# A change to a kernel

A Trainium2 kernel in Tile. Each change is traced through the code before it is run; then its result is given, and at the end why.

## The inputs

From the reference program:

~~~python
D_MODEL = 2048
BATCH = 1
SEQ = 1024
DEPTH = 1
D_MIX = D_MODEL
D_BRANCH = D_MIX // 4
RWKV_HEAD = 64
RWKV_HEADS = D_BRANCH // RWKV_HEAD
RWKV_LORA_W = 64
RWKV_LORA_A = 64
RWKV_GN_EPS = 64e-5
ATT_HEAD = 64
ATT_Q_HEADS = D_BRANCH // ATT_HEAD
ATT_KV_HEADS = 2
ATT_GROUP = ATT_Q_HEADS // ATT_KV_HEADS
WINDOW = 128
ATT_BLOCK = WINDOW
NEG_INF = -1e30
POOL_WINDOWS = (2, 4, 8, 16)
POOL_GROUPS = len(POOL_WINDOWS)
POOL_CH = D_BRANCH // POOL_GROUPS
SGU_CHUNK = 128
SGU_GROUPS = 4
SGU_CH = D_BRANCH // SGU_GROUPS
LN_EPS = 1e-5
NORM_EPS = 1e-6
A_COLS = 3 * D_BRANCH + RWKV_LORA_W + RWKV_LORA_A
B_COLS = D_BRANCH + 2 * ATT_KV_HEADS * ATT_HEAD
C_COLS = D_BRANCH
D_COLS = 2 * D_BRANCH
G_COLS = D_MIX
D_IN = A_COLS + B_COLS + C_COLS + D_COLS + G_COLS
SPLITS = (A_COLS, A_COLS + B_COLS, A_COLS + B_COLS + C_COLS, A_COLS + B_COLS + C_COLS + D_COLS)
kernel_name = 'hybrid_parallel_rwkv7_swa_pool_sgu'
_first_inputs = setup_inputs
~~~

The reference program's inputs, by name, type and shape:

~~~text
x: float32 [1, 1024, 2048]
pre_norm_w: float32 [1, 2048]
post_norm_w: float32 [1, 2048]
w_in: float32 [1, 2048, 6016]
shift_mu: float32 [1, 1664]
rwkv_w0: float32 [1, 512]
rwkv_w_up: float32 [1, 64, 512]
rwkv_a0: float32 [1, 512]
rwkv_a_up: float32 [1, 64, 512]
rwkv_k_k: float32 [1, 512]
rwkv_k_a: float32 [1, 512]
rwkv_r_k: float32 [1, 8, 64]
rwkv_ln_w: float32 [1, 512]
rwkv_ln_b: float32 [1, 512]
attn_sinks: float32 [1, 8]
pool_w: float32 [1, 4, 128, 128]
pool_scale: float32 [1, 512]
sgu_norm_w: float32 [1, 512]
sgu_w: float32 [1, 4, 128, 128]
sgu_b: float32 [1, 4, 128]
w_out: float32 [1, 2048, 2048]
~~~

## The kernel

This version passes the check below. Parts that the changes do not touch are left out, as marked.

~~~python
import math
from contextlib import ExitStack
import numpy as np
import concourse.bass as bass
import concourse.tile as tile
from concourse import mybir
F32 = mybir.dt.float32
F32R = mybir.dt.float32r
I32 = mybir.dt.int32
AF = mybir.ActivationFunctionType
ALU = mybir.AluOpType
AX = mybir.AxisListType
PSUM = bass.MemoryType.PSUM
DRAM = bass.MemoryType.DRAM
P = 128
D = 2048
KT = D // P
T = 512
NHALF = 2
MT = 47
HD = 64
C = 64
NC = T // C
NHP = 4
WIN = 128
DECAY = math.exp(-0.5)
GN_EPS = 64e-5
LN_EPS = 1e-5
RMS_EPS = 1e-6
HALF = (slice(0, 64), slice(64, 128))
PERIOD = 10
DMA_STEPS = 4
EARLY = 4
YB = 4
CSTEP = C * C + C
BLOCKS = 2 * NC * CSTEP
VECS = ["shift_mu", "rwkv_w0", "rwkv_a0", "rwkv_k_k", "rwkv_k_a", "rwkv_r_k", "rwkv_ln_w", "rwkv_ln_b",
        "pool_scale", "sgu_norm_w", "pre_norm_w"]
VCOLS = [13, 4, 4, 4, 4, 4, 4, 4, 4, 4, 16]
POOL_W = (2, 4, 8, 16)
SHAPES = [("ident", P), ("bones", P), ("mki", P), ("m32", C), ("dist", 2 * WIN), ("rcnt", 64), ("triu", P)]
class Layer:
    def __init__(self, tc, es, A, out):
        self.tc, self.nc, self.A, self.out = tc, tc.nc, A, out
        self.n = 0
        self.ahead = {}
        def pool(name, bufs, **kw):
            return es.enter_context(tc.tile_pool(name=name, bufs=bufs, **kw))
        self.cp = pool("const", 1)
        self.gp = pool("gen", 78)
        self.wrp = pool("wraw", 3)
        self.whp = pool("whi", 3)
        self.wlp = pool("wlo", 3)
        self.sm = pool("small", 4)
        self.fp = pool("fsub", 1)
        self.dp = pool("scratch", 2, space=DRAM)
        self.dpc = pool("blocks", 1, space=DRAM)
        self.ps_pj = pool("ps_pj", 2, space=PSUM)
        self.ps_pr = pool("ps_pr", 2, space=PSUM)
        self.ps_ch = pool("ps_ch", 1, space=PSUM)
        self.ps_y = pool("ps_y", 1, space=PSUM)
        self.ps_ot = pool("ps_ot", 2, space=PSUM)
        warm = self.tile(self.sm, [P, 1], "warm")
        self.nc.vector.memset(warm, 0.0)
        self.nc.scalar.activation(out=warm, in_=warm, func=AF.Square)
        self.constants()
    def tile(self, pl, shape, tag, dt=F32):
        self.n += 1
        return pl.tile(list(shape), dt, tag=tag, name=f"{tag}{self.n}")
    def g(self, shape=(P, T), dt=F32):
        return self.tile(self.gp, shape, "g", dt)
    def ps(self, pl, shape=(P, T)):
        return self.tile(pl, shape, pl.name)
    def const(self, name, shape, src=None, queue=None, dt=F32):
        t = self.cp.tile(list(shape), dt, name=name)
        if src is not None:
            (queue or self.nc.gpsimd).dma_start(out=t, in_=src)
        return t
    def constants(self):
        nc, A = self.nc, self.A
        self.sv = self.const("sv", [P, sum(VCOLS)], A["vecs"], nc.scalar)
        off = 0
        v = {}
        for name, n in zip(VECS, VCOLS):
            v[name] = self.sv[:, off:off + n]
            off += n
# ... lines 87 to 100 left out
        self.omm = drv[:, 0:13]
        nc.vector.tensor_scalar(out=self.omm, in0=v["shift_mu"], scalar1=-1.0, scalar2=1.0, op0=ALU.mult, op1=ALU.add)
        dv = [drv[:, 13 + 4 * i:17 + 4 * i] for i in range(6)]
        self.w0h, self.a0h, self.nkk, self.hkk, self.hka, self.omh = dv
        for o, i, m in ((self.w0h, "rwkv_w0", 0.5), (self.a0h, "rwkv_a0", 0.5), (self.nkk, "rwkv_k_k", -1.0),
                        (self.hkk, "rwkv_k_k", 0.5), (self.hka, "rwkv_k_a", 0.5)):
            nc.vector.tensor_scalar(out=o, in0=v[i], scalar1=m, scalar2=None, op0=ALU.mult)
        nc.vector.tensor_scalar(out=self.omh, in0=self.hka, scalar1=-1.0, scalar2=1.0, op0=ALU.mult, op1=ALU.add)
        self.carry = self.const("carry", [P, 13])
        self.state = self.const("state", [P, 4, HD])
        self.pcarry = self.const("pcarry", [P, 4, 16])
        for t in (self.carry, self.state, self.pcarry):
            nc.gpsimd.memset(t, 0.0)
        self.dram_t = [[self.dpc.tile([BLOCKS], F32, name=f"dt{i}{j}") for j in range(2)] for i in range(2)]
        self.dram_o = self.dpc.tile([4, 4, P, T], F32, name="dram_o")
        self.t16 = self.const("t16", [64, 16, 16], A["eye16"])
        self.kprev = [self.const(f"kprev{i}", [P, WIN]) for i in range(2)]
        self.vprev = self.const("vprev", [P, P])
    def rsqrt(self, x, n, scale, eps):
        v_ = self.nc.vector
        v = self.tile(self.sm, [P, n], "nv")
        v_.tensor_scalar(out=v, in0=x, scalar1=scale, scalar2=eps, op0=ALU.mult, op1=ALU.add)
        y = self.tile(self.sm, [P, n], "ny")
        v_.tensor_scalar(out=y.bitcast(I32), in0=v.bitcast(I32), scalar1=1, scalar2=None, op0=ALU.logical_shift_right)
        v_.tensor_scalar(out=y.bitcast(I32), in0=y.bitcast(I32), scalar1=-1, scalar2=0x5F3759DF,
                         op0=ALU.mult, op1=ALU.add)
        for _ in range(3):
            a = self.tile(self.sm, [P, n], "na")
            v_.tensor_tensor(out=a, in0=y, in1=y, op=ALU.mult)
            v_.scalar_tensor_tensor(out=a, in0=a, scalar=-0.5, in1=v, op0=ALU.mult, op1=ALU.mult)
            y2 = self.tile(self.sm, [P, n], "ny")
            v_.scalar_tensor_tensor(out=y2, in0=a, scalar=1.5, in1=y, op0=ALU.add, op1=ALU.mult)
            y = y2
        return y
    def split(self, raw, hi, lo):
        self.nc.scalar.copy(out=hi, in_=raw)
        self.nc.vector.tensor_tensor(out=lo, in0=raw, in1=hi.bitcast(F32), op=ALU.subtract)
    def x_load(self, hf, k):
        x = self.g()
        (self.nc.gpsimd if hf else self.nc.sync).dma_start(out=x, in_=self.A["xT"][hf, :, k * T:(k + 1) * T])
        return x
    def x_square(self, k, x, accs):
        nc = self.nc
        i = k % len(accs)
        if k < len(accs):
            nc.scalar.activation(out=accs[i], in_=x, func=AF.Square)
            return
        sq = self.g()
        nc.scalar.activation(out=sq, in_=x, func=AF.Square)
        (nc.vector if i else nc.gpsimd).tensor_tensor(out=accs[i], in0=accs[i], in1=sq, op=ALU.add)
    def x_rstd(self, hf, accs):
        nc = self.nc
        p = self.ps(self.ps_ot)
        for j in range(4):
            for i, acc in enumerate(accs):
                nc.tensor.matmul(p[:, j:j + 1], acc[:, j * P:(j + 1) * P], self.ones, start=i == 0,
                                 stop=i == len(accs) - 1)
        rs = self.rsqrt(p[:, 0:4], 4, 1.0 / D, RMS_EPS)
        yield
        p = self.ps(self.ps_ot)
        for j in range(4):
            nc.tensor.matmul(p[:, j * P:(j + 1) * P], rs[:, j:j + 1].to_broadcast([P, P]), self.ident, start=True, stop=True)
        self.rstd[hf] = self.g()
        nc.scalar.copy(out=self.rstd[hf], in_=p)
    def first_half(self):
        nc = self.nc
        self.h, self.rstd = [], [None] * NHALF
        xs = []
        for k in range(KT):
            if k in (0, 4):
                self.ahead[12, k // 4] = self.w_load(12, k // 4)
            with self.tc.high_priority():
                xs.append(self.x_load(0, k))
        for k in range(KT):
            with self.tc.high_priority():
                hi, lo = self.g(dt=F32R), self.g(dt=F32R)
                w = self.v["pre_norm_w"][:, k:k + 1]
                nc.scalar.activation(out=hi, in_=xs[k], func=AF.Copy, scale=w)
                nc.vector.scalar_tensor_tensor(out=lo, in0=xs[k], scalar=w, in1=hi.bitcast(F32),
                                               op0=ALU.mult, op1=ALU.subtract)
            self.h.append((hi, lo))
        accs = [self.g(), self.g()]
        for k in range(KT):
            self.x_square(k, xs[k], accs)
        rstd = self.x_rstd(0, accs)
        for m, pl in ((12, self.ps_pj), (0, self.ps_pj), (4, self.ps_pr), (8, self.ps_pr)):
            self.ahead[m] = self.proj(m, pl)
            if m == 4:
                for _ in rstd:
                    pass
    def x_stats(self, hf):
        accs, xs = [self.g()], []
        for k in range(KT + 4):
            if k < KT:
                xs.append(self.x_load(hf, k))
            if k >= 4:
                self.x_square(k - 4, xs.pop(0), accs)
            if k % 2:
                yield
        yield from self.x_rstd(hf, accs)
    def second_half(self):
        nc = self.nc
        h, xs = [], []
        for k in range(KT + 2):
            if k < KT:
                xs.append(self.x_load(1, k))
            if k >= 2:
                x, hi, lo = xs.pop(0), self.g(dt=F32R), self.g(dt=F32R)
                nc.vector.scalar_tensor_tensor(out=x, in0=x, scalar=self.v["pre_norm_w"][:, k - 2:k - 1], in1=self.rstd[1],
                                               op0=ALU.mult, op1=ALU.mult)
                self.split(x, hi, lo)
                h.append((hi, lo))
            yield
        self.h = h
    def w_load(self, m, half):
        with self.tc.high_priority():
            raw = self.tile(self.wrp, [P, 2, T], "wr")
            self.nc.sync.dma_start(out=raw.rearrange("p a b -> p (a b)"),
                                   in_=self.A["w_in"][m, :, half * 1024:(half + 1) * 1024])
        return raw
    def proj(self, m, pl=None):
        nc = self.nc
        p = self.ps(pl or self.ps_pj)
        for half in range(2):
            raw = self.ahead.pop((m, half), None) or self.w_load(m, half)
            for q in range(2):
                with self.tc.high_priority():
                    hi = self.tile(self.whp, [P, 4, P], "wh", F32R)
                    lo = self.tile(self.wlp, [P, 4, P], "wl", F32R)
                    self.split(raw[:, q], hi.rearrange("p a b -> p (a b)"), lo.rearrange("p a b -> p (a b)"))
                for kk in range(4):
                    k = half * 8 + q * 4 + kk
                    hh, hl = self.h[k]
                    nc.tensor.matmul(p, hi[:, kk], hh, start=k == 0, stop=False)
                    nc.tensor.matmul(p, hi[:, kk], hl, start=False, stop=False)
                    nc.tensor.matmul(p, lo[:, kk], hh, start=False, stop=k == KT - 1)
        return p
    def gate(self, j, branch):
        nc = self.nc
        pg = yield 31 + j
        th = self.g()
        nc.scalar.activation(out=th, in_=pg, func=AF.Tanh, scale=0.5)
        nc.vector.scalar_tensor_tensor(out=th, in0=th, scalar=1.0, in1=pg, op0=ALU.add, op1=ALU.mult)
        nc.vector.scalar_tensor_tensor(out=th, in0=th, scalar=0.5, in1=branch, op0=ALU.mult, op1=ALU.mult)
        self.y[j] = th
    def shift(self, pz, m, out):
        nc = self.nc
        mu = self.v["shift_mu"][:, m:m + 1]
        t1 = self.g()
        nc.scalar.activation(out=t1, in_=pz, func=AF.Identity, scale=self.omm[:, m:m + 1])
        nc.vector.scalar_tensor_tensor(out=out[:, 1:T], in0=pz[:, 0:T - 1], scalar=mu, in1=t1[:, 1:T],
                                       op0=ALU.mult, op1=ALU.add)
        nc.vector.scalar_tensor_tensor(out=out[:, 0:1], in0=self.carry[:, m:m + 1], scalar=mu, in1=t1[:, 0:1],
                                       op0=ALU.mult, op1=ALU.add)
        nc.vector.tensor_copy(out=self.carry[:, m:m + 1], in_=pz[:, T - 1:T])
    def lora_in(self):
        nc = self.nc
        lo = self.g()
        self.shift((yield 12), 12, lo)
        self.wup = self.g()
        nc.sync.dma_start(out=self.wup, in_=self.A["wup"])
        self.lt = self.g()
        nc.scalar.activation(out=self.lt[0:64], in_=lo[0:64], func=AF.Tanh)
        nc.vector.tensor_copy(out=self.lt[64:128], in_=lo[64:128])
    def head_rows(self, d, h):
        d = d[h * NC * CSTEP:(h + 1) * NC * CSTEP].rearrange("(c r) -> c r", r=CSTEP)[:, 0:C * C]
        return d.rearrange("c (s t) -> s c t", t=C)
    def diagonal(self, d):
        d = d.rearrange("(i r) -> i r", r=CSTEP // 4)[:, 0:16 * C]
        return d.rearrange("i (s t) -> i s t", t=C)[:, :, 0:16]
    def rwkv_prep(self, hp):
        nc, H = self.nc, HALF
# ... lines 273 to 278 left out
        yield
        pw = self.ps(self.ps_pr)
        nc.tensor.matmul(pw, self.wup[0:64, hp * P:hp * P + P], self.lt[0:64, :], start=True, stop=True)
        pa = self.ps(self.ps_pr)
        nc.tensor.matmul(pa, self.wup[64:128, hp * P:hp * P + P], self.lt[64:128, :], start=True, stop=True)
        lw = self.g()
        nc.scalar.activation(out=lw, in_=pw, func=AF.Tanh, scale=0.5, bias=col(self.w0h))
        tha = self.g()
        nc.scalar.activation(out=tha, in_=pa, func=AF.Tanh, scale=0.5, bias=col(self.a0h))
        nc.vector.tensor_scalar(out=lw, in0=lw, scalar1=-0.5 * DECAY, scalar2=-0.5 * DECAY, op0=ALU.mult, op1=ALU.add)
        cum = self.g()
        nc.vector.tensor_tensor_scan(out=cum, data0=self.cmask, data1=lw, initial=0.0, op0=ALU.mult, op1=ALU.add)
        E = self.g([P, NC, C + 1])
        nc.gpsimd.memset(E[:, :, 0:1], 1.0)
        nc.scalar.activation(out=E[:, :, 1:C + 1], in_=v3(cum), func=AF.Exp)
        e1, e2 = E[:, :, 1:C + 1], E[:, :, 0:C]
        e3 = self.g()
        nc.scalar.activation(out=e3, in_=cum, func=AF.Exp, scale=-1.0)
        f = self.g()
        nc.vector.tensor_scalar(out=f, in0=tha, scalar1=col(self.hka), scalar2=col(self.omh), op0=ALU.mult, op1=ALU.add)
        fa = self.g()
        nc.scalar.activation(out=fa, in_=tha, func=AF.Identity, scale=col(self.hkk), bias=col(self.hkk))
        sq = self.g()
        nc.scalar.activation(out=sq, in_=k, func=AF.Square, scale=col(self.v["rwkv_k_k"]))
# ... lines 303 to 333 left out
        r2 = self.tile(self.sm, [P, NC], "r2")
# ... lines 335 to 339 left out
        L, M = self.g([P, NC, C]), self.g([P, NC, C])
# ... lines 341 to 355 left out
        LB = self.tile(self.fp, [64, 16, 16], "LB")
        dl = self.tile(self.dp, [BLOCKS], "dl")
# ... lines 358 to 360 left out
        for _ in range(DMA_STEPS):
            yield
        T16 = self.t16
        for i in range(1, 16):
            tmp = self.tile(self.fp, [64, 15, 15], "ftmp")
# ... lines 366 to 368 left out
        T16t = self.tile(self.fp, [64, 16, 16], "T16t")
        nc.scalar.copy(out=T16t, in_=T16.rearrange("p t c -> p c t"))
        TA, TAT = self.g([P, NC, C]), self.g([P, NC, C])
# ... lines 372 to 375 left out
        for _ in range(DMA_STEPS):
            yield
        L32 = self.g([P, NC, C])
        nc.gpsimd.tensor_tensor(out=L32, in0=L, in1=self.m32.unsqueeze(1).to_broadcast([P, NC, C]), op=ALU.mult)
        def part(t, i):
            return t.rearrange("p c (b i u) -> p c b i u", b=2, i=2)[:, :, :, i]
        def pairs(lhsT, rhs, i):
            p = self.ps(self.ps_pr, [P, NC, 2, 16])
            r = part(rhs, i)
            for c in range(NC):
                for h in range(2):
                    nc.tensor.matmul(p[H[h], c], lhsT[H[h], c], r[H[h], c], start=True, stop=True)
            return p
        Q = self.g([P, NC, C])
        nc.gpsimd.memset(Q, 0.0)
        nc.scalar.copy(out=part(Q, 0), in_=pairs(L32, TA, 0))
# ... lines 392 to 416 left out
        BK = [self.g([P, NC, HD]) for h in range(2)]
        SV = [self.g([P, NC, HD]) for h in range(2)]
        UV = [self.g([P, NC, HD]) for h in range(2)]
# ... lines 420 to 433 left out
        rkb = self.tile(self.sm, [P, P], "rkb")
# ... lines 435 to 439 left out
    def rwkv_chain(self, st):
        nc, H = self.nc, HALF
        hp, comb, TT, M, BK, SV, UV, r2, E = [st[x] for x in ("hp", "comb", "TT", "M", "BK", "SV", "UV", "r2", "E")]
# ... lines 443 to 445 left out
        def outputs(cs):
            for c in cs:
                for h in range(2):
                    nc.tensor.matmul(yp[H[h], c], comb[h][c // 4][:, c % 4, C:2 * C], SV[h][:, c], start=c == 0,
                                     stop=False, skip_group_check=True)
            for c in cs:
                for h in range(2):
                    nc.tensor.matmul(yp[H[h], c], M[H[h], c], UV[h][H[h], c], start=False, stop=c == NC - 1,
                                     skip_group_check=True)
        for c in range(NC):
# ... lines 456 to 460 left out
            SD = self.tile(self.sm, [P, HD], "SD")
# ... lines 462 to 464 left out
            X = self.tile(self.sm, [P, HD], "X")
# ... lines 466 to 483 left out
        sm = self.tile(self.sm, [P, NC], "gm")
# ... lines 485 to 488 left out
        s2 = self.g([P, NC, HD])
        nc.scalar.activation(out=s2, in_=d, func=AF.Square)
        vs = self.tile(self.sm, [P, NC], "gv")
# ... lines 492 to 506 left out
    def attention(self, hf):
# ... lines 508 to 521 left out
        nc.scalar.copy(out=vs, in_=p)
# ... lines 523 to 525 left out
        nc.scalar.copy(out=vt, in_=p)
        yb = [self.g() for _ in range(4)]
        sink = self.sink.rearrange("p (g a x) -> p g x a", g=2, x=2)
        def scores(b, g, k0):
# ... lines 530 to 549 left out
            mx = self.tile(self.sm, [P, 2, 2], "mx")
            for x in range(2):
                nc.vector.tensor_reduce(out=mx[:, x], in_=sc[x][:, :, k0:], axis=AX.X, op=ALU.max)
            nm = self.tile(self.sm, [P, 2, 2], "nm")
            nc.vector.tensor_tensor(out=nm, in0=mx, in1=sink[:, g], op=ALU.max)
            es = self.tile(self.sm, [P, 2, 2], "es")
# ... lines 556 to 558 left out
            den = self.tile(self.sm, [P, 2, 2], "den")
# ... lines 560 to 605 left out
        return yb
    def pooling(self, hf):
        nc = self.nc
        os, out = [], []
        pw = self.g([P, 4, P])
        nc.sync.dma_start(out=pw, in_=self.A["pool_w"])
        def mix(g):
            p = self.ps(self.ps_ot)
            nc.tensor.matmul(p, pw[:, g], os[g], start=True, stop=True)
            y = self.g()
            nc.scalar.activation(out=y, in_=p, func=AF.Copy, scale=self.v["pool_scale"][:, g:g + 1])
            out.append(y)
# ... lines 618 to 641 left out
    def gating_unit(self):
        nc = self.nc
        wsT, sgub = self.g([P, 4, P]), self.g([P, 4, P])
        nc.sync.dma_start(out=wsT, in_=self.A["sgu_w"])
        nc.sync.dma_start(out=sgub, in_=self.A["sgu_b"].partition_broadcast(P))
        nc.gpsimd.tensor_tensor(out=wsT, in0=wsT, in1=self.triu.unsqueeze(1).to_broadcast([P, 4, P]), op=ALU.mult)
        def gelu(m):
            p = yield m
            t = self.g()
            nc.scalar.activation(out=t, in_=p, func=AF.Gelu)
            return t
        vc = []
        for j in range(4):
            vc.append((yield from gelu(27 + j)))
        u = [(yield from gelu(23))]
        vn = []
        for c in range(4):
            p = self.ps(self.ps_ot, [P, 4, P])
            for j in range(4):
                nc.tensor.transpose(p[:, j], vc[j][:, c * P:(c + 1) * P], self.ident)
            t = self.g()
            nc.scalar.copy(out=t, in_=p.rearrange("p j d -> p (j d)"))
            vn.append(t)
        mv = self.tile(self.sm, [P, 4, 2], "mv")
        for c in range(4):
            st = self.tile(self.sm, [P, 6], "bn")
# ... lines 668 to 670 left out
        for c in range(4):
            nc.vector.tensor_scalar(out=vn[c], in0=vn[c], scalar1=mv[:, c, 0:1], scalar2=rs[:, c:c + 1],
                                    op0=ALU.subtract, op1=ALU.mult)
        out = []
        for g in range(4):
            if g < 3:
                u.append((yield from gelu(24 + g)))
            p = self.ps(self.ps_ot, [P, 4, P])
            for c in range(4):
                nc.tensor.matmul(p[:, c], vn[c][:, g * P:(g + 1) * P], wsT[:, g], start=True, stop=True)
            s = self.g([P, 4, P])
            nc.vector.scalar_tensor_tensor(out=s, in0=p, scalar=self.v["sgu_norm_w"][:, g:g + 1],
                                           in1=sgub[:, g].unsqueeze(1).to_broadcast([P, 4, P]),
                                           op0=ALU.mult, op1=ALU.add)
            s = s.rearrange("p c t -> p (c t)")
            nc.gpsimd.tensor_tensor(out=s, in0=s, in1=u[g], op=ALU.mult)
            out.append(s)
        return out
    def out_weights(self, cb, i, hi, lo):
        with self.tc.high_priority():
            raw = self.tile(self.wrp, [P, 2, T], "wr")
            self.nc.sync.dma_start(out=raw.rearrange("p a b -> p (a b)"),
                                   in_=self.A["w_out"][cb, :, i * 1024:(i + 1) * 1024])
            for q in range(2):
                self.split(raw[:, q], hi[q], lo[q])
    def out_products(self, p, y, m, hi, lo, k):
        nc = self.nc
        yh, yl = y[k]
        ms = slice(m * P, (m + 1) * P)
        nc.tensor.matmul(p, yh[:, ms], hi, start=k == 0, stop=False)
        nc.tensor.matmul(p, yh[:, ms], lo, start=False, stop=False)
        nc.tensor.matmul(p, yl[:, ms], hi, start=False, stop=k == KT - 1)
    def split_y(self):
        hi, lo = self.g(dt=F32R), self.g(dt=F32R)
        self.split(self.y[OUT_ORDER[len(self.y_split)]], hi, lo)
        self.y_split.append((hi, lo))
    def out_evac(self, p, pwb, ssq):
        t, junk = self.g(), self.g()
        self.nc.scalar.activation(out=junk, in_=p, func=AF.Square, accum_out=ssq)
        self.nc.vector.tensor_tensor(out=t, in0=p, in1=pwb, op=ALU.mult)
        return t
    def out_proj(self, hf, back=None):
        nc = self.nc
        last = hf == NHALF - 1
        ssq = self.tile(self.sm, [P, 4, 4], "ssq")
        y = self.y_split
        while len(y) < KT:
            self.split_y()
        o = [[None] * 4 for _ in range(4)]
        for cb in range(4):
            pwb = self.g()
            nc.gpsimd.dma_start(out=pwb, in_=self.A["post_norm_w"][cb * T:(cb + 1) * T].partition_broadcast(P))
            if last and cb == 3:
                break
            p = [self.ps(self.ps_pj if m < 2 else self.ps_pr) for m in range(4)]
            for i in range(KT // 2):
                with self.tc.high_priority():
                    hi = [self.tile(self.whp, [P, T], "wh", F32R) for _ in range(2)]
                    lo = [self.tile(self.wlp, [P, T], "wl", F32R) for _ in range(2)]
                self.out_weights(cb, i, hi, lo)
                for q in range(2):
                    for m in range(4):
                        self.out_products(p[m], y, m, hi[q], lo[q], 2 * i + q)
                if back is not None:
                    next(back, None)
            for m in range(4):
                o[m][cb] = self.out_evac(p[m], pwb, ssq[:, m, cb:cb + 1])
                if not last or cb < 2:
                    nc.gpsimd.dma_start(out=self.dram_o[m, cb], in_=o[m][cb])
                    o[m][cb] = None
        if not last:
            for _ in back:
                pass
            return ssq
        w = []
        for i in range(KT // 2):
            hi, lo = [self.g(dt=F32R) for _ in range(2)], [self.g(dt=F32R) for _ in range(2)]
            self.out_weights(3, i, hi, lo)
            w += zip(hi, lo)
        for m in range(4):
            p = self.ps(self.ps_pj)
            for k in range(KT):
                self.out_products(p, y, m, w[k][0], w[k][1], k)
            o[m][3] = self.out_evac(p, pwb, ssq[:, m, 3:4])
            rs = self.post_rstd(ssq[:, m:m + 1], 1)
            for cb in (3, 2, 0, 1):
                self.residual(hf, m, cb, o[m][cb], rs[:, 0:1])
    def post_rstd(self, ssq, n):
        s = self.tile(self.sm, [P, n], "ss")
        self.nc.vector.tensor_reduce(out=s, in_=ssq, axis=AX.X, op=ALU.add)
        return self.rsqrt(s, n, 1.0 / D, RMS_EPS)
    def residual(self, hf, m, cb, o, rs):
        nc = self.nc
        rows, cols = slice(hf * T + m * P, hf * T + (m + 1) * P), slice(cb * T, (cb + 1) * T)
        if o is None:
            o = self.g()
            nc.gpsimd.dma_start(out=o, in_=self.dram_o[m, cb])
        x = self.g()
        nc.gpsimd.dma_start(out=x, in_=self.A["x"][rows, cols])
        nc.vector.scalar_tensor_tensor(out=o, in0=o, scalar=rs, in1=x, op0=ALU.mult, op1=ALU.add)
        nc.sync.dma_start(out=self.out[rows, cols], in_=o)
    def finish(self, hf, ssq):
        rs = self.post_rstd(ssq, 4)
        for m in range(4):
            for cb in range(4):
                yield
                self.residual(hf, m, cb, None, rs[:, m:m + 1])
    def rwkv(self, hp):
        st = yield from self.rwkv_prep(hp)
        ya = yield from self.rwkv_chain(st)
        yield
        yield from self.gate(hp, ya)
    def gated(self, j, branch):
        y = yield from branch
        for i in range(4):
            yield from self.gate(j + i, y[i])
    def mixers(self, hf, back, start):
        self.y, self.y_split, fed = [None] * KT, [], 1
        done = object()
        class Run:
            def __init__(r, gen):
                r.gen, r.want = gen, next(gen, done)
            def proj(r):
                p = self.ahead.pop(r.want, None) or self.proj(r.want)
                if hf == 0:
                    t = self.g()
                    self.nc.vector.tensor_tensor(out=t, in0=p, in1=self.rstd[0], op=ALU.mult)
                    p = t
                r.want = r.gen.send(p)
            def step(r):
                if r.want is None:
                    r.want = next(r.gen, done)
        def feed(r):
            try:
                r.proj()
            except StopIteration:
                r.want = done
        lora = Run(self.lora_in())
        feed(lora)
        rw, nxt, tick = [], 0, 0
        rest, later = [], [lambda: self.gated(4, self.attention(hf)), lambda: self.gated(8, self.pooling(hf)),
                           lambda: self.gated(12, self.gating_unit())]
        while True:
            lead = None
            if nxt < NHP and tick >= nxt * PERIOD:
                rw.append(Run(self.rwkv(nxt)))
                nxt += 1
            for r in rw + rest:
                if isinstance(r.want, int):
                    lead = r
                    break
            if lead is None and later:
                rest.append(Run(later.pop(0)()))
                lead = rest[-1]
            if lead is not None:
                fed += 1
                if fed >= MT:
                    for _ in range(EARLY):
                        self.split_y()
                feed(lead)
            elif nxt == NHP and all(r.want is done for r in rw + rest):
                break
            tick += 1
            for r in rw:
                for _ in range(2):
                    r.step()
            for r in rest:
                r.step()
            if tick >= start:
                next(back, None)
        for _ in back:
            pass
    def run(self):
        self.first_half()
        zero = self.g()
        self.nc.gpsimd.memset(zero, 0.0)
        for d in self.dram_t:
            for t in d:
                for h in range(2):
                    self.nc.gpsimd.dma_start(out=self.head_rows(t, h), in_=zero[HALF[h]].rearrange("p (c t) -> p c t", c=NC))
        self.mixers(0, self.x_stats(1), 30)
        ssq = self.out_proj(0, self.second_half())
        self.mixers(1, self.finish(0, ssq), 4)
        self.out_proj(1)
def shape_constants():
    s, t = np.arange(64)[:, None], np.arange(64)[None]
    p = np.arange(P)
    f = np.float32
    c = {}
    c["ident"] = np.eye(P)
    c["bones"] = p[:, None] // 64 == p[None] // 64
    c["mki"] = np.tile(np.concatenate([t > s, t >= s], 1), (2, 1))
    c["m32"] = np.tile((s // 32 == t // 32) & (s % 32 < 16) & (t % 32 >= 16), (2, 1))
    dist = p[:, None] + WIN - np.arange(2 * WIN)[None]
    c["dist"] = np.where((dist >= 0) & (dist < WIN), dist, 1e33)
    c["rcnt"] = np.tile(np.concatenate([1.0 / np.minimum(np.arange(16) + 1, w) for w in POOL_W])[None], (P, 1))
    c["triu"] = p[None] >= p[:, None]
    return {"shapes": np.concatenate([c[n].astype(f) for n, _ in SHAPES], 1),
            "eye16": np.tile(np.eye(16, dtype=f)[None], (64, 1, 1))}
def lay_out(inputs):
# ... lines 871 to 873 left out
    r["x"] = np.ascontiguousarray(x)
    r["xT"] = np.ascontiguousarray(x.T.reshape(KT, P, NHALF, T).transpose(2, 1, 0, 3)).reshape(NHALF, P, KT * T)
    r["w_in"] = np.ascontiguousarray(a["w_in"][0].reshape(KT, P, MT, P).transpose(2, 1, 0, 3)).reshape(MT, P, KT * P)
    r["w_out"] = np.ascontiguousarray(a["w_out"][0].reshape(KT, P, 4, T)[OUT_ORDER].transpose(2, 1, 0, 3)).reshape(4, P, KT * T)
    r["vecs"] = np.concatenate([a[n][0].reshape(-1, P).T for n in VECS], 1)
    r["wup"] = np.concatenate([a["rwkv_w_up"][0], a["rwkv_a_up"][0]], 0)
# ... lines 880 to 883 left out
    r["post_norm_w"] = np.ascontiguousarray(a["post_norm_w"][0])
    return {k: np.ascontiguousarray(v) for k, v in r.items()}
OUT_ORDER = [4 + j for j in range(12)] + [0, 1, 2, 3]
def kernel(**inputs):
    import concourse.bacc as bacc
    from concourse.bass_utils import run_bass_kernel_spmd
    nc = bacc.Bacc("TRN2", target_bir_lowering=False, num_devices=1)
    arrays = lay_out(inputs)
    aps = {k: nc.dram_tensor(f"in_{k}", v.shape, mybir.dt.from_np(v.dtype), kind="ExternalInput").ap()
           for k, v in arrays.items()}
    out = nc.dram_tensor("out_y", (NHALF * T, D), F32, kind="ExternalOutput").ap()
    with tile.TileContext(nc) as tc:
        with ExitStack() as es:
            Layer(tc, es, aps, out).run()
    r = run_bass_kernel_spmd(nc, [{f"in_{k}": v for k, v in arrays.items()}], core_ids=[0])
    return r.results[0]["out_y"].reshape(1, NHALF * T, D)
~~~

## The check

Each version is built for the chip and then run in the instruction-level simulator with its race detector on. The run must end, and the outputs must be finite and agree with the reference within bounds. A version can fail by a data race, a semaphore race, a deadlock, NaN or inf, wrong values, a read of memory that it has not written, or a refusal by the build. The simulator fills memory that was never written with NaN and refuses most reads of bytes that still belong to an earlier tile. Tile gives a tile its slot at its first write; tiles of one tag take their slots in the order in which the code first writes them, while other ready work may be reordered; a deadlock over slots is found when the kernel is built.

## Change 1, to the kernel above

~~~diff
--- before.py
+++ after.py
@@ -31,6 +31,10 @@
 PERIOD = 10
 DMA_STEPS = 4
 EARLY = 4
+KH = 4
+SK = 2 * KH
+AHEAD = (12, 0, 4, 8, 1, 5, 9, 2, 6, 10, 3, 7)
+SOLO = 12
 YB = 4
 CSTEP = C * C + C
 BLOCKS = 2 * NC * CSTEP
@@ -43,12 +47,14 @@
     def __init__(self, tc, es, A, out):
         self.tc, self.nc, self.A, self.out = tc, tc.nc, A, out
         self.n = 0
-        self.ahead = {}
+        self.early = {}
         def pool(name, bufs, **kw):
             return es.enter_context(tc.tile_pool(name=name, bufs=bufs, **kw))
         self.cp = pool("const", 1)
-        self.gp = pool("gen", 78)
-        self.wrp = pool("wraw", 3)
+        self.gp = pool("gen", 66)
+        self.wrp = pool("wraw", 5)
+        self.wsp = pool("wsum", 4)
+        self.evp = pool("evac", 5)
         self.whp = pool("whi", 3)
         self.wlp = pool("wlo", 3)
         self.sm = pool("small", 4)
@@ -113,6 +119,8 @@
             nc.gpsimd.memset(t, 0.0)
         self.dram_t = [[self.dpc.tile([BLOCKS], F32, name=f"dt{i}{j}") for j in range(2)] for i in range(2)]
         self.dram_o = self.dpc.tile([4, 4, P, T], F32, name="dram_o")
+        self.part = [[self.dpc.tile([P, T], F32, name=f"part{m}_{hf}") for hf in range(NHALF)] for m in range(MT)]
+        self.rest = {m: self.dpc.tile([P, T], F32, name=f"rest{m}") for m in AHEAD}
         self.t16 = self.const("t16", [64, 16, 16], A["eye16"])
         self.kprev = [self.const(f"kprev{i}", [P, WIN]) for i in range(2)]
         self.vprev = self.const("vprev", [P, P])
@@ -135,9 +143,9 @@
     def split(self, raw, hi, lo):
         self.nc.scalar.copy(out=hi, in_=raw)
         self.nc.vector.tensor_tensor(out=lo, in0=raw, in1=hi.bitcast(F32), op=ALU.subtract)
-    def x_load(self, hf, k):
+    def x_load(self, hf, k, queue=None):
         x = self.g()
-        (self.nc.gpsimd if hf else self.nc.sync).dma_start(out=x, in_=self.A["xT"][hf, :, k * T:(k + 1) * T])
+        (queue or self.nc.gpsimd).dma_start(out=x, in_=self.A["xT"][hf, :, k * T:(k + 1) * T])
         return x
     def x_square(self, k, x, accs):
         nc = self.nc
@@ -162,51 +170,160 @@
             nc.tensor.matmul(p[:, j * P:(j + 1) * P], rs[:, j:j + 1].to_broadcast([P, P]), self.ident, start=True, stop=True)
         self.rstd[hf] = self.g()
         nc.scalar.copy(out=self.rstd[hf], in_=p)
-    def first_half(self):
+    def begin(self):
         nc = self.nc
         self.h, self.rstd = [], [None] * NHALF
-        xs = []
-        for k in range(KT):
-            if k in (0, 4):
-                self.ahead[12, k // 4] = self.w_load(12, k // 4)
+        xb = []
+        for k in range(SK, KT):
+            if k in (SK, SK + 4):
+                self.early[AHEAD[(k - SK) // 4]] = self.w_load(AHEAD[(k - SK) // 4], 1)
             with self.tc.high_priority():
-                xs.append(self.x_load(0, k))
-        for k in range(KT):
+                xb.append(self.x_load(0, k, nc.sync))
+        for k in range(SK, KT):
             with self.tc.high_priority():
-                hi, lo = self.g(dt=F32R), self.g(dt=F32R)
+                x, hi, lo = xb[k - SK], self.g(dt=F32R), self.g(dt=F32R)
                 w = self.v["pre_norm_w"][:, k:k + 1]
-                nc.scalar.activation(out=hi, in_=xs[k], func=AF.Copy, scale=w)
-                nc.vector.scalar_tensor_tensor(out=lo, in0=xs[k], scalar=w, in1=hi.bitcast(F32),
-                                               op0=ALU.mult, op1=ALU.subtract)
+                nc.scalar.activation(out=hi, in_=x, func=AF.Copy, scale=w)
+                nc.vector.scalar_tensor_tensor(out=lo, in0=x, scalar=w, in1=hi.bitcast(F32), op0=ALU.mult, op1=ALU.subtract)
             self.h.append((hi, lo))
+        self.xa = [[], []]
+        with self.tc.high_priority():
+            self.xa[0] = [self.x_load(0, k, nc.sync) for k in range(SK)]
         accs = [self.g(), self.g()]
-        for k in range(KT):
-            self.x_square(k, xs[k], accs)
+        for k, x in enumerate(xb + self.xa[0]):
+            self.x_square(k, x, accs)
         rstd = self.x_rstd(0, accs)
-        for m, pl in ((12, self.ps_pj), (0, self.ps_pj), (4, self.ps_pr), (8, self.ps_pr)):
-            self.ahead[m] = self.proj(m, pl)
-            if m == 4:
+        held = []
+        def evacuate():
+            m, p = held.pop(0)
+            t = self.tile(self.evp, [P, T], "ev")
+            nc.vector.tensor_tensor(out=t, in0=p, in1=self.rstd[0], op=ALU.mult)
+            nc.gpsimd.dma_start(out=self.rest[m], in_=t)
+        for i, m in enumerate(AHEAD):
+            held.append((m, self.proj(m, (self.ps_pj, self.ps_pr)[i // 2 % 2])))
+            if i == 2:
                 for _ in rstd:
                     pass
-    def x_stats(self, hf):
-        accs, xs = [self.g()], []
-        for k in range(KT + 4):
-            if k < KT:
-                xs.append(self.x_load(hf, k))
-            if k >= 4:
-                self.x_square(k - 4, xs.pop(0), accs)
-            if k % 2:
-                yield
-        yield from self.x_rstd(hf, accs)
-    def second_half(self):
-        nc = self.nc
-        h, xs = [], []
-        for k in range(KT + 2):
-            if k < KT:
-                xs.append(self.x_load(1, k))
-            if k >= 2:
+                accs = [self.g(), self.g()]
+                xb = []
+                for k in range(KT):
+                    x = self.x_load(1, (k + SK) % KT, nc.sync)
+                    if k >= KT - SK:
+                        self.xa[1].append(x)
+                    self.x_square(k, x, accs)
+            if i >= 2:
+                evacuate()
+            if i == 5:
+                for _ in self.x_rstd(1, accs):
+                    pass
+                self.operands()
+        while held:
+            evacuate()
+    def operands(self):
+        nc = self.nc
+        names = ("b11", "b21", "b22", "t1", "t2", "t3", "t4")
+        self.ops = {n: [] for n in names}
+        for kk in range(KH):
+            b11, b21, b12, b22 = (self.xa[hf][kk + KH * i] for hf in range(2) for i in range(2))
+            for hf, (x, y) in enumerate(((b11, b21), (b12, b22))):
+                for t, k in ((x, kk), (y, kk + KH)):
+                    nc.vector.scalar_tensor_tensor(out=t, in0=t, scalar=self.v["pre_norm_w"][:, k:k + 1],
+                                                   in1=self.rstd[hf], op0=ALU.mult, op1=ALU.mult)
+            t1, t2, t4 = self.g(), self.g(), self.g()
+            nc.vector.tensor_tensor(out=t1, in0=b12, in1=b11, op=ALU.subtract)
+            nc.vector.tensor_tensor(out=t2, in0=b22, in1=t1, op=ALU.subtract)
+            t3 = b12
+            nc.gpsimd.tensor_tensor(out=t3, in0=b22, in1=b12, op=ALU.subtract)
+            nc.gpsimd.tensor_tensor(out=t4, in0=b21, in1=t2, op=ALU.subtract)
+            for n, x in zip(names, (b11, b21, b22, t1, t2, t3, t4)):
+                hi, lo = self.g(dt=F32R), self.g(dt=F32R)
+                self.split(x, hi, lo)
+                self.ops[n].append((hi, lo))
+    def strassen(self):
+        nc, tt = self.nc, self.nc.vector.tensor_tensor
+        def combine(op, a, b):
+            with self.tc.high_priority():
+                s = self.tile(self.wsp, [P, T], "ws")
+                tt(out=s, in0=a, in1=b, op=op)
+            return s
+        def product(p, w, name, first):
+            with self.tc.high_priority():
+                hi = self.tile(self.whp, [P, KH, P], "wh", F32R)
+                lo = self.tile(self.wlp, [P, KH, P], "wl", F32R)
+                self.split(w, hi.rearrange("p a b -> p (a b)"), lo.rearrange("p a b -> p (a b)"))
+            for kk, (hh, hl) in enumerate(self.ops[name]):
+                last = kk == KH - 1
+                nc.tensor.matmul(p, hi[:, kk], hh, start=first and kk == 0, stop=False, skip_group_check=True)
+                nc.tensor.matmul(p, hi[:, kk], hl, start=False, stop=False, skip_group_check=True)
+                nc.tensor.matmul(p, lo[:, kk], hh, start=False, stop=last, skip_group_check=True)
+        def evac():
+            return self.tile(self.evp, [P, T], "ev")
+        def copy(p):
+            t = evac()
+            nc.scalar.copy(out=t, in_=p)
+            return t
+        def store(m, hf, t):
+            nc.gpsimd.dma_start(out=self.part[m][hf], in_=t)
+        def add(c, p, m, hf):
+            tt(out=c, in0=p, in1=c, op=ALU.add)
+            store(m, hf, c)
+        def pair(m1, m2):
+            r1, r2 = self.w_load(m1, 0), self.w_load(m2, 0)
+            a11, a12, a21, a22 = r1[:, 0], r1[:, 1], r2[:, 0], r2[:, 1]
+            x, y, z = self.ps(self.ps_pj), self.ps(self.ps_pr), self.ps(self.ps_ot)
+            product(x, a11, "b11", True)
+            c1 = copy(x)
+            product(z, a12, "b21", True)
+            add(c1, z, m1, 0)
+            yield
+            s1 = combine(ALU.add, a21, a22)
+            s2 = combine(ALU.subtract, s1, a11)
+            product(x, s2, "t2", False)
+            c2 = copy(x)
+            product(y, s1, "t1", True)
+            s3 = combine(ALU.subtract, a11, a21)
+            product(x, s3, "t3", False)
+            c3 = copy(x)
+            add(c3, y, m2, 1)
+            yield
+            s4 = combine(ALU.subtract, a12, s2)
+            product(y, s4, "b22", False)
+            add(c2, y, m1, 1)
+            product(x, a22, "t4", False)
+            store(m2, 0, copy(x))
+        def solo(m):
+            r = self.w_load(m, 0)
+            x, z = self.ps(self.ps_pj), self.ps(self.ps_ot)
+            product(x, r[:, 0], "b11", True)
+            c1 = copy(x)
+            product(z, r[:, 1], "b21", True)
+            add(c1, z, m, 0)
+            product(x, r[:, 0], "t1", False)
+            product(x, r[:, 1], "b22", False)
+            store(m, 1, copy(x))
+        solo(SOLO)
+        ms = [m for m in range(MT) if m != SOLO]
+        before = None
+        for i in range(0, len(ms), 2):
+            now = pair(ms[i], ms[i + 1])
+            next(now)
+            if before is not None:
+                for _ in before:
+                    pass
+            next(now)
+            before = now
+        for _ in before:
+            pass
+    def half_input(self, hf):
+        nc = self.nc
+        h, xs, n = [], [], KT - SK
+        for i in range(n + 2):
+            if i < n:
+                xs.append(self.x_load(hf, SK + i))
+            if i >= 2:
                 x, hi, lo = xs.pop(0), self.g(dt=F32R), self.g(dt=F32R)
-                nc.vector.scalar_tensor_tensor(out=x, in0=x, scalar=self.v["pre_norm_w"][:, k - 2:k - 1], in1=self.rstd[1],
+                k = SK + i - 2
+                nc.vector.scalar_tensor_tensor(out=x, in0=x, scalar=self.v["pre_norm_w"][:, k:k + 1], in1=self.rstd[hf],
                                                op0=ALU.mult, op1=ALU.mult)
                 self.split(x, hi, lo)
                 h.append((hi, lo))
@@ -221,20 +338,30 @@
     def proj(self, m, pl=None):
         nc = self.nc
         p = self.ps(pl or self.ps_pj)
-        for half in range(2):
-            raw = self.ahead.pop((m, half), None) or self.w_load(m, half)
-            for q in range(2):
-                with self.tc.high_priority():
-                    hi = self.tile(self.whp, [P, 4, P], "wh", F32R)
-                    lo = self.tile(self.wlp, [P, 4, P], "wl", F32R)
-                    self.split(raw[:, q], hi.rearrange("p a b -> p (a b)"), lo.rearrange("p a b -> p (a b)"))
-                for kk in range(4):
-                    k = half * 8 + q * 4 + kk
-                    hh, hl = self.h[k]
-                    nc.tensor.matmul(p, hi[:, kk], hh, start=k == 0, stop=False)
-                    nc.tensor.matmul(p, hi[:, kk], hl, start=False, stop=False)
-                    nc.tensor.matmul(p, lo[:, kk], hh, start=False, stop=k == KT - 1)
+        raw = self.early.pop(m, None) or self.w_load(m, 1)
+        for q in range(2):
+            with self.tc.high_priority():
+                hi = self.tile(self.whp, [P, 4, P], "wh", F32R)
+                lo = self.tile(self.wlp, [P, 4, P], "wl", F32R)
+                self.split(raw[:, q], hi.rearrange("p a b -> p (a b)"), lo.rearrange("p a b -> p (a b)"))
+            for kk in range(4):
+                k = q * 4 + kk
+                hh, hl = self.h[k]
+                nc.tensor.matmul(p, hi[:, kk], hh, start=k == 0, stop=False)
+                nc.tensor.matmul(p, hi[:, kk], hl, start=False, stop=False)
+                nc.tensor.matmul(p, lo[:, kk], hh, start=False, stop=k == KT - SK - 1)
         return p
+    def column(self, hf, m):
+        with self.tc.high_priority():
+            part = self.tile(self.evp, [P, T], "ev")
+            self.nc.sync.dma_start(out=part, in_=self.part[m][hf])
+        t = self.g()
+        if hf == 0 and m in self.rest:
+            self.nc.sync.dma_start(out=t, in_=self.rest[m])
+            self.nc.gpsimd.tensor_tensor(out=t, in0=t, in1=part, op=ALU.add)
+        else:
+            self.nc.vector.tensor_tensor(out=t, in0=self.proj(m), in1=part, op=ALU.add)
+        return t
     def gate(self, j, branch):
         nc = self.nc
         pg = yield 31 + j
@@ -791,12 +918,7 @@
             def __init__(r, gen):
                 r.gen, r.want = gen, next(gen, done)
             def proj(r):
-                p = self.ahead.pop(r.want, None) or self.proj(r.want)
-                if hf == 0:
-                    t = self.g()
-                    self.nc.vector.tensor_tensor(out=t, in0=p, in1=self.rstd[0], op=ALU.mult)
-                    p = t
-                r.want = r.gen.send(p)
+                r.want = r.gen.send(self.column(hf, r.want))
             def step(r):
                 if r.want is None:
                     r.want = next(r.gen, done)
@@ -841,15 +963,18 @@
         for _ in back:
             pass
     def run(self):
-        self.first_half()
+        self.begin()
         zero = self.g()
         self.nc.gpsimd.memset(zero, 0.0)
         for d in self.dram_t:
             for t in d:
                 for h in range(2):
                     self.nc.gpsimd.dma_start(out=self.head_rows(t, h), in_=zero[HALF[h]].rearrange("p (c t) -> p c t", c=NC))
-        self.mixers(0, self.x_stats(1), 30)
-        ssq = self.out_proj(0, self.second_half())
+        self.strassen()
+        for _ in self.half_input(0):
+            pass
+        self.mixers(0, iter(()), 30)
+        ssq = self.out_proj(0, self.half_input(1))
         self.mixers(1, self.finish(0, ssq), 4)
         self.out_proj(1)
 def shape_constants():
~~~

### Trace

**Step 1. The diff in order.**
- Constants KH=4, SK=8, AHEAD (12 column blocks), SOLO=12.
- Pools: "gen" goes from 78 to 66 and "wraw" from 3 to 5. New are "wsum" (4) and "evac" (5).
- DRAM: 94 `part` tiles and 12 `rest` tiles.
- `x_load` takes a queue.
- `first_half`, `x_stats` and `second_half` give way to `begin`, `operands`, `strassen` and `half_input`.
- `proj` covers k 8..15 only. `column` adds the stored part.
- `mixers` calls `column`, and `run` is reordered. `out_proj`, `out_evac` and `residual` are unchanged.

**Step 2. Is the seven-product algebra right?** The generator yields hf0/i0, hf0/i1, hf1/i0, hf1/i1, which matches `b11, b21, b12, b22`. The operands are t1=b12-b11, t2=b22-t1, t3=b22-b12 and t4=b21-t2.
- x holds A11·b11, and with A12·b21 it gives (m1,0).
- x then adds S2·t2 (c2) and S3·t3 (c3). c3 plus S1·t1 gives (m2,1).
- y adds (A12-S2)·b22, and c2+y gives (m1,1).
- x adds A22·t4, whose sign is already flipped, and gives (m2,0).

These are the correct four blocks. `t3 = b12` overwrites b12 after its last other reader, t1. In `solo`, A11·b11 + A11·t1 = A11·b12, and adding A12·b22 is right.

**Step 3. Do the written-bits survive?** x starts with `first=True`, and later products use start=False in its own bank. The PSUM page of the Trainium skill says that the last flag acts as 0x0 and that copies do not alter the bits, so x accumulates. y and z each start with True, in separate pools. This closes.

**Step 4. Are all new reads written first?** SOLO covers block 12. The other 46 blocks form 23 pairs, and each pair stores all four parts. `rest[m]` is written for all 12 AHEAD blocks and carries `rstd[0]`; the parts carry their rstd through `operands`. For the other hf=0 columns, `half_input(0)` is drained before `mixers`. `early[12]` and `early[0]` hold half 1, the same columns that `proj` reads. The gpsimd add in `column` takes two SBUF tiles, so it is legal.

**Step 5. Small pools.** In `strassen`, two pairs overlap.
- wraw needs 4 of 5, and each PSUM pool has 2 banks for x, y and z.
- The previous pair's third part is traced before the current pair's second part, so its y is released without needing the new one.
- In `begin`, `proj` 4 wants the first ps_pj bank again, and `evacuate` at i=2 has released it.

No cycle appears here.

**Step 6. SBUF space.** E is [P,8,65] fp32 = 2080 B, and pooling's [P, 16 + T] tiles are 2112 B, so a gen slot is 2112 B. Twelve fewer slots save 25344 B. Added are 2·4096 + 4·2048 + 5·2048 = 26624 B. The net growth is 1280 B. Tiles in the new version:
- gen 139392, wraw 20480, wsum 8192, evac 10240, whi and wlo 12288: 190592 B.
- fsub about 2976, small about 6144, and printed constants with shapes about 7936: 207648 B.

The usable 208 KiB is about 212,800 B. The left-out constants (cmask, ones, sink and others) cannot be added exactly. A [P,T] cmask and a [P,P] ones would take 2560 B, which still leaves room. No overflow is shown.

**Step 7. gen slots in `begin`.** At `operands`, h takes 16, xa 16 and rstd 2: 34 tiles. Each kk takes 3+14 tiles and later releases 4 xa plus 3 temporaries. After kk=0 the count is 44 and after kk=1 it is 54. At kk=2 the demand reaches 71, above 66. Does this lock? The h tiles wait for `proj` 6..11, whose tiles are wh, wl, wr, PSUM and ev, none from gen. That work can proceed ahead and release 16. Then kk=3 peaks at 48+17=65. Closed.

**Step 8. gen slots in `mixers`.** Formerly h took 32 of 78, leaving 46; now it takes 16 of 66, leaving 50. hf=1 gains one tile `t` per column, and hf=0 had such a tile already. Bodies are partly left out, but nothing printed makes this tighter.

**Step 9. gen slots at the end of `out_proj(1)`.** This function did not change, but its pool did. Counting tiles that must live together:
- `while len(y) < KT: self.split_y()` gives 16 pairs: 32 tiles.
- For cb=2, `if not last or cb < 2` is false, so `o[m][2]` stays in SBUF: 4 tiles.
- `pwb` for cb=3 is loaded before `break`: 1 tile.
- `hi, lo = [self.g(dt=F32R) ...]` over 8 trips gives 8·4 = 32 tiles.

The total is 32+4+1+32 = 69. The old pool of 78 held this with 9 spare; the new one has 66.

**Step 10. Can any of the 69 be released early, as in Step 7?** After 37 other tiles, 29 slots remain for w. Trips i=0..6 take 28, and `hi` for k=14 takes the last. `lo` for k=14 and both tiles of k=15 have no slot.
- The last reader of each y tile and each earlier w tile is in m=3.
- m=3 and m=2 need `self.ps(self.ps_pj)`, which has two banks. m=2 needs the bank of m=0, which is released only after `out_evac` of m=0. That needs k=15, the missing w.
- `o[0][2]` is released after `residual`, which needs `rs` from `ssq[:, 0]`, whose column 3 comes from that same `out_evac`.
- `pwb` is read by all four evacuations.

All the holders wait on matmuls that wait for the missing slots. Reordering cannot help: m=0 and m=1, the only blocks with banks, both need k=15.

**Step 11. Weighing.** The algebra, DRAM coverage and pairing close by their lines, and Step 7's excess is relieved by work that needs no gen slot. Step 10's cycle has no such relief and holds on every schedule. The forecast is that the build finds a deadlock over the "gen" slots at the final weight tiles.

Verdict before the run: it deadlocks (chance of passing: 4 in 100).

### Result

The version deadlocked.

~~~text
DeadlockException: Deadlock detected!
Tile ps_pj3488_16237 (needed by I-16238, InstMatmult from kernel.py::827) is waiting for a slot of tag 'ps_pj' of pool 'ps_pj' (bufs=2); all of that tag's slots are held by ps_pj3452_16047, ps_pj3470_16142.
Tile g3449_16039 (needed by I-16044, InstTensorTensor from kernel.py::145) is waiting for a slot of tag 'g' of pool 'gen' (bufs=66); all of that tag's slots are held by g3210_14967, g3211_14968, g3212_14971, g3213_14972, g3214_14975, g3215_14976, g3216_14979, g3217_14980, g3228_15027, g3229_15028, g3230_15031, g3231_15032, g3232_15035, g3233_15036, g3234_15039, g3235_15040, g3236_15043, g3237_15044, g3238_15047, g3239_15048, g3240_15051, g3241_15052, g3242_15055, g3243_15056, g3244_15059, g3245_15060, g3246_15063, g3247_15064, g3248_15067, g3249_15068, g3250_15071, g3251_15072, g3403_15949, g3 [cut]
If the tiles on a line above must be live at the same time, raise bufs= for their tag or give some of them another tag.
  line 1020, in kernel: with tile.TileContext(nc) as tc:
~~~

## Trying a fix

Steps 9 and 10 found this: 69 live tiles against bufs=66. g3449 is `lo` for k=14, written by `split`; ps_pj3452 and ps_pj3470 are m=0 and m=1. The first `out_evac` needs two more, so five must leave "gen"; "wsum" and "evac" are idle there.

~~~diff
--- before.py
+++ after.py
@@ -872,5 +872,6 @@
         w = []
         for i in range(KT // 2):
-            hi, lo = [self.g(dt=F32R) for _ in range(2)], [self.g(dt=F32R) for _ in range(2)]
+            pl, tag = ((self.wsp, "ws"), (self.evp, "ev"))[i] if i < 2 else (self.gp, "g")
+            hi, lo = [[self.tile(pl, [P, T], tag, F32R) for _ in range(2)] for _ in range(2)]
             self.out_weights(3, i, hi, lo)
             w += zip(hi, lo)
~~~

Trips 0 and 1 take four "ws" and four "ev" slots, whose earlier tiles end with `strassen` and the last `column`. "gen" then holds 32+4+1+24 = 61, and 63 with `junk` and `t`, below 66. No pool grows, so the space total stays as Step 6 left it. The main risk is a fault behind the build: the accuracy of the seven-product sums. Chance of passing: 85 in 100.

The patched version passed the check.

The run confirms that the build now completes and the outputs agree; it was not run on a chip. The patch cures the fault for the check and keeps the pool sizes. "The first `out_evac` needs two more" is wrong: `junk` can be released before `t`. The two are `t` and `x` in `residual`, so five still holds. Trip 1's weights now wait for the last `column` tiles to release "ev" slots. Moving `x` to "evac" could be part of another mend.

## Why change 1 failed

The message gives the deciding rule: a tile waits while live tiles hold all of its tag's slots. Here every holder waits on products that need the missing tile. Before the change, `pool("gen", 78)` held the 69, and `t` and `x` as well, 71 in all, with 7 slots spare; the unchanged `out_proj` was safe only by that margin.

On a chip. The build stops while the instructions are being ordered, so no program exists and nothing reaches a chip.

The trace in hindsight. The forecast was right, and Steps 9 and 10 decided it. Step 6 left its sum open over left-out constants, and Step 8 leaned on left-out mixer bodies. The patched version, with the same pool sizes and the same `mixers` and `residual`, settles both by passing. It also settles the seven-product algebra of Step 2. Step 7's figures of 71 at kk=2 and 65 at kk=3 are too high: each of the seven sources can be released after its own `split`, so the 17 new tiles never have to live beside all four `xa` tiles. Live tiles at kk=2 need reach only 54+3+6+2 = 65, which fits in 66. Only kk=3 would pass 66, at 64+11 = 75, if the 16 h tiles were still held; with them released it needs 59. The release by `proj` that Step 7 names is therefore needed at kk=3, and the passing run, which keeps `operands`, bears it out.

To carry over. When a change shrinks a shared pool, recount the peak of live tiles in every function that draws on its tag, unchanged ones included, and check whether any holder can be released without the tile that is waiting.
